# A change to a kernel

A Trainium2 kernel in raw Bass. Each change is traced through the code before it is run; then its result is given, and at the end why.

## The inputs

From the reference program:

~~~python
D_MODEL = 1024
BATCH = 1
SEQ = 1024
DEPTH = 1
N_ATTN_HEADS = 8
HEAD_DIM = 64
ATTN_WIDTH = N_ATTN_HEADS * HEAD_DIM
CONV_GROUPS = 8
CONV_WIDTH = 512
CONV_K = 3
D_FF = 4 * D_MODEL
PLE_DIM = 256
Q_BLOCK = 128
EPS = 1e-6
SPLIT_SIZES = (ATTN_WIDTH, ATTN_WIDTH, ATTN_WIDTH, CONV_WIDTH, CONV_WIDTH, CONV_WIDTH, D_MODEL, D_MODEL)
SPLIT_POINTS = tuple(int(v) for v in np.cumsum(SPLIT_SIZES)[:-1])
D_IN = sum(SPLIT_SIZES)
DEPTH_2 = 2
N_MEM = 256
BLOCK_Q = 128
MIX_WIDTH = D_MODEL
MEM_WIDTH = D_MODEL // 4
MAIN_WIDTH = MIX_WIDTH - MEM_WIDTH
MEM_HEADS = 4
MEM_DIM = MEM_WIDTH // MEM_HEADS
MLA_V = 64
MLA_HEADS = MAIN_WIDTH // MLA_V
MLA_NOPE = 64
MLA_ROPE = 32
MLA_QK = MLA_NOPE + MLA_ROPE
Q_LORA = 384
KV_LORA = 256
ROPE_THETA = 10000.0
MAX_POS_OFFSET = 4096
FOX_DIM = 64
FOX_HEADS = MAIN_WIDTH // FOX_DIM
N_A = (DEPTH_2 + 1) // 2
N_B = DEPTH_2 // 2
A_IN = Q_LORA + KV_LORA + MLA_ROPE + MEM_WIDTH + MIX_WIDTH
_drawn_inputs = setup_inputs
def setup_inputs(seed=0):
    out = dict(first_inputs(seed))
    for name, value in second_inputs(seed + 1).items():
        if name != "x":
            out[name + "_2"] = value
    return out
def setup_inputs(seed=0):
    import zlib
    import numpy as np
    out = dict(_drawn_inputs(seed))
    spreads = {}
    factors = {'g_ple': 8.0,
     'norm_pre_2': 5.145,
     'norm_post_2': 7.744,
     'mem_norm_2': 8.0,
     'q_norm_a_2': 8.0,
     'kv_norm_a_2': 8.0}
    for name, (base, spread) in spreads.items():
        noise = np.random.default_rng([zlib.crc32(name.encode()), seed]).standard_normal(out[name].shape)
        drawn = base * np.exp(spread * noise) if base else spread * noise
        out[name] = __import__('jax').numpy.asarray(drawn.astype(out[name].dtype))
    for name, factor in factors.items():
        out[name] = (out[name] * factor).astype(out[name].dtype)
    return out
~~~

## The kernel

This version passes the check below. Parts that the changes do not touch are left out, as marked.

~~~python
from contextlib import ExitStack
import numpy as np
import concourse.bass as bass
from concourse import mybir
F32 = mybir.dt.float32
F32R = mybir.dt.float32r
I32 = mybir.dt.int32
ALU = mybir.AluOpType
ACT = mybir.ActivationFunctionType
AX = mybir.AxisListType
P = 128
S = 1024
D = 1024
KT = D // P
HALF = 512
N_MEM = 256
EPS = 1e-6
SB_PAIRS = 4
# ... lines 19 to 25 left out
SCALE_MLA = 96.0 ** -0.5
# ... lines 27 to 38 left out
V_QN, V_KVN = 80, 83
# ... lines 40 to 47 left out
TOTAL_SLABS = sum(N_SLABS.values())
class Tally:
    def __init__(self):
        self.counts = {}
    def now(self, what):
        return self.counts.get(what if isinstance(what, str) else id(what), 0)
    def take(self, what, k=1):
        before = self.now(what)
        self.counts[what if isinstance(what, str) else id(what)] = before + k
        return before
    def next(self, what, k=1):
        return self.take(what, k) + k
def program(nc, wall, vecs, consts, xt, pt, memt, pos, spill_x, spill_o, spill_out, spill_gate, out):
    ctx = ExitStack()
    def sb(name, shape, dt):
        return ctx.enter_context(nc.sbuf_tensor(name, shape, dt))
    def sem(name):
        return ctx.enter_context(nc.semaphore(name))
# ... lines 66 to 75 left out
    wh = sb("wh", [P, 2, KT, P], F32R)
    wl = sb("wl", [P, 2, KT, P], F32R)
    with nc.sbuf_tensor("xold_t", [P, KT, S], F32) as xold_t, nc.sbuf_tensor("z_t", [P, KT, S], F32) as z_t:
        pass
    with ExitStack() as second:
        qa2_h, qa2_l, ka2_h, ka2_l = (second.enter_context(nc.sbuf_tensor(n, [P, S], F32R))
# ... lines 82 to 86 left out
    hh = sb("hh", [P, KT, S], F32R)
    hl = sb("hl", [P, KT, S], F32R)
# ... lines 89 to 92 left out
    def at(unit, name, shape, dt, extra=0):
        with ExitStack() as s:
            if unit or extra:
                s.enter_context(nc.sbuf_tensor(name + "_below", [P, unit * UNIT // 4 + extra // 4], F32))
            t = s.enter_context(nc.sbuf_tensor(name, shape, dt))
        return t
# ... lines 99 to 129 left out
    row_sb = at(26, "row_sb", [P, S], F32)
    fr, ff = at(24, "fr", [P, S], F32), at(25, "ff", [P, S], F32)
    p_t = at(16, "p_t", [P, 2, S], F32)
    p_h, p_l = at(20, "p_h", [P, 2, S], F32R), at(16, "p_l", [P, 2, S], F32R)
    pp = [at(u, f"pp{u}", [P, S], F32)[:, :] for u in (18, 19, 22, 23)] + [y_t[:, k, :] for k in range(4)]
    pg = [at(u, f"pg{u}", [P, S], F32) for u in (20, 12)]
# ... lines 136 to 141 stand in the diff
    km_l = [at(18 + 2 * i, f"km_l{i}", [P, 2, N_MEM], F32R, 2048) for i in range(2)]
    vm_h = [at(19 + 2 * i, f"vm_h{i}", [P, 2, 2 * P], F32R) for i in range(2)]
    vm_l = [at(19 + 2 * i, f"vm_l{i}", [P, 2, 2 * P], F32R, 2048) for i in range(2)]
    prob = [[at(16, "prob00", [P, S], F32), at(17, "prob01", [P, S], F32)],
            [at(22, "prob10", [P, S], F32), at(23, "prob11", [P, S], F32)]]
    pt_h = [at(24 + i, f"pt_h{i}", [P, HALF], F32R) for i in range(2)]
# ... lines 148 to 150 left out
    cq_t, ckv_t = at(3, "cq_t", [P, 3, S], F32), at(6, "ckv_t", [P, 2, S], F32)
    cq_h, cq_l = at(0, "cq_h", [P, 3, S], F32R), at(8, "cq_l", [P, 3, S], F32R)
    ckv_h, ckv_l = at(11, "ckv_h", [P, 2, S], F32R), at(13, "ckv_l", [P, 2, S], F32R)
    qa_h, qa_l = at(3, "qa_h", [P, S], F32R), at(4, "qa_l", [P, S], F32R)
    ka_h, ka_l = at(5, "ka_h", [P, S], F32R), at(6, "ka_l", [P, S], F32R)
# ... lines 156 to 162 left out
    trig = at(18, "trig", [P, S], F32)
    qf = at(19, "qf", [P, S], F32)
# ... lines 165 to 176 left out
    gt, gt_late = ([at(u + i, f"gt{u + i}", [P, S], F32) for i in range(2)] for u in (1, 16))
    go = [at(22 + i, f"go{i}", [P, S], F32) for i in range(4)]
    ps = ctx.enter_context(nc.psum_tensor("ps", [P, 2, S], F32))
# ... lines 180 to 182 left out
    init_in, p_in, m_in, pos_in, xold_in = map(sem, ("init_in", "p_in", "m_in", "pos_in", "xold_in"))
    x_in = [sem(f"x_in{k}") for k in range(KT)]
    raw_in, out_in = [sem(f"raw_in{i}") for i in range(2)], [sem(f"out_in{i}") for i in range(4)]
    ot_out, spill_done, end_out = map(sem, ("ot_out", "spill_done", "end_out"))
    w_high, w_split, slab_begun, work_done = map(sem, ("w_high", "w_split", "slab_begun", "work_done"))
    work_free = [sem(f"work_free{i}") for i in range(2)]
    act_end, dve_end, act_chain, dve_chain = map(sem, ("act_end", "dve_end", "act_chain", "dve_chain"))
    const_ready = sem("const_ready")
    high_ready, tile_ready, tile_split = map(sem, ("high_ready", "tile_ready", "tile_split"))
    sq_ready, sq_used, rt_ready, rs_ready = map(sem, ("sq_ready", "sq_used", "rt_ready", "rs_ready"))
    msq_ready, macc_ready, mstat_done = map(sem, ("msq_ready", "macc_ready", "mstat_done"))
    nt_ready, nh_ready, norm_ready = map(sem, ("nt_ready", "nh_ready", "norm_ready"))
    upd_ready, final_ready = map(sem, ("upd_ready", "final_ready"))
    ln_ready, sp_ready, sph_ready, spl_ready = map(sem, ("ln_ready", "sp_ready", "sph_ready", "spl_ready"))
    tri_done, d_ready, pwh_ready, pwl_ready = map(sem, ("tri_done", "d_ready", "pwh_ready", "pwl_ready"))
    av_done, oh_ready, o_ready = map(sem, ("av_done", "oh_ready", "o_ready"))
    abs_ready, ea_ready, pw_ready, rest_done = map(sem, ("abs_ready", "ea_ready", "pw_ready", "rest_done"))
    z_done, z_free, piece_done, piece_free = map(sem, ("z_done", "z_free", "piece_done", "piece_free"))
    op_left, o_in = map(sem, ("op_left", "o_in"))
# ... lines 202 to 207 stand in the diff
    ls_ready, inv_ready, ot_made = map(sem, ("ls_ready", "inv_ready", "ot_made"))
    q_done, kv_done, vt_done = map(sem, ("q_done", "kv_done", "vt_done"))
    qh_ready, ql_ready, kvf_ready, kh_ready, kl_ready, vh_ready, vl_ready = \
        map(sem, ("qh_ready", "ql_ready", "kvf_ready", "kh_ready", "kl_ready", "vh_ready", "vl_ready"))
    fox_ready, fpiece_done, fpiece_free = map(sem, ("fox_ready", "fpiece_done", "fpiece_free"))
    fq_ready, fk_ready, fbias_ready, fqx_ready, fkx_ready, fvh_ready, fvl_ready = \
        map(sem, ("fq_ready", "fk_ready", "fbias_ready", "fqx_ready", "fkx_ready", "fvh_ready", "fvl_ready"))
    gate_out, gate_in = [sem(f"gate_out{i}") for i in range(2)], sem("gate_in")
    silu_ready = sem("silu_ready")
    block = ctx.enter_context(nc.Block())
    def barrier(eng, t, me):
        eng.drain().then_inc(me, 1)
        n = t.next("end")
        eng.wait_ge(act_end, n)
        eng.wait_ge(dve_end, n)
    SB_UNITS = []
# ... lines 224 to 256 left out
    HEAD_TILES = [(c, kb, max(kb * P - c * HALF, 0)) for c in range(2) for kb in range(4 * c + 4)]
# ... lines 258 to 265 left out
    FOX_PARTS = {a + i: (piece, *ks) for a, piece in ((0, "v"), (9, "q"), (16, "k"))
# ... lines 267 to 305 left out
    def _(pool):
        def split(s, slab_words):
            loaded, begun, high = slab_words
            pool.wait_ge(raw_in[s], loaded)
            if begun is not None:
                pool.wait_ge(slab_begun, begun)
            pool.tensor_tensor(wh[:, s, :, :], raw[:, s, :, :], ones.unsqueeze(1).broadcast_to([P, KT, P]), ALU.mult).then_inc(w_high, 1)
            pool.wait_ge(w_high, high)
            pool.tensor_tensor(wl[:, s, :, :], raw[:, s, :, :], wh[:, s, :, :].bitcast(F32), ALU.subtract).then_inc(w_split, 1)
# ... lines 315 to 319 left out
        if TOTAL_SLABS % 2:
            last = TOTAL_SLABS - 1
            split(0, (8 * last + 16, last, last + 1))
    @block.tensor
    def _(pe):
        t = Tally()
        def work():
            w = t.take("work")
            if w >= 2:
                pe.wait_ge(work_free[w % 2], w // 2)
            return w, w % 2
        def evacuated(w):
            pe.wait_ge(work_free[w % 2], w // 2 + 1)
        def slab():
            s = t.take("slab")
            pe.wait_ge(w_split, s + 1)
            t.fresh = True
            return s % 2
        def proj(w, sl, ks, rh, rl, n=S, ready=None, read=None):
            halves = [(a, min(a + HALF, n)) for a in range(0, n, HALF)]
            for i, k in enumerate(ks):
                if ready:
                    ready(i)
                for j, (lw, r) in enumerate(((wh, rh), (wh, rl), (wl, rh))):
                    for a, b in halves:
                        m = pe.matmul(ps[:, w, a:b], lw[:, sl, k, :], r[:, i, a:b],
                                      start=(i == 0 and j == 0), stop=(i == len(ks) - 1 and j == 2))
                        if t.fresh:
                            m.then_inc(slab_begun, 1)
                            t.fresh = False
                if read is not None and k != ks[-1]:
                    m.then_inc(read, 1)
            m.then_inc(work_done, 1)
        def product(ks, rh, rl, n=S, ready=None, sl=None, read=None):
            sl = slab() if sl is None else sl
# ... lines 355 to 389 stand in the diff
                m = pe.transpose(ps[:, slot, j * P:(j + 1) * P], src[:, j * P:(j + 1) * P], ident)
                if j == 0 and slab_next:
                    m.then_inc(slab_begun, 1)
            m.then_inc(work_done, 1)
            return w
        def clear_sums(bank):
            pe.matmul(ob[:, bank, 0:8], zero_r[:, :].bitcast(F32), ones[:, 0:8], start=True, stop=True, skip_group_check=True)
        def column_sums(src, n, bank):
            for j in range(n // P):
                m = pe.matmul(ob[:, bank, j:j + 1], src[:, j * P:(j + 1) * P], ones[:, 0:1],
                              start=False, stop=True, skip_group_check=True)
            return m
        def square_sums(k, ktiles, n, bank=0):
            pe.wait_ge(sq_ready, t.next(sq_ready))
            if k == 0:
                clear_sums(bank)
            column_sums(sq[t.take("sq") % 2], n, bank).then_inc(sq_used, 1)
        def tile_sums(ktiles, n, bank=0):
# ... lines 408 to 410 left out
            if ktiles > 2:
                pe.wait_ge(sq_used, first + ktiles - 1)
                column_sums(acc if ktiles == KT else cq_acc, n, bank)
            for i in range(first + max(ktiles - 1, 0) if ktiles > 2 else first, first + ktiles):
                pe.wait_ge(sq_ready, i + 1)
                column_sums(sq[i % 2], n, bank).then_inc(sq_used, 1)
        def sums_so_far(ktiles, late, bank=0):
# ... lines 418 to 420 left out
            pe.wait_ge(sq_used, t.sq_first + ktiles - late)
            column_sums(acc, S, bank)
        def late_sum(k, bank=0):
            pe.wait_ge(sq_ready, t.sq_first + k + 1)
            column_sums(sq[(t.sq_first + k) % 2], S, bank).then_inc(sq_used, 1)
        def with_late_sums(wait_tile, bank=0):
            def ready(k):
                if k == KT - 2:
                    sums_so_far(KT, 2, bank)
                elif k == KT - 1:
                    late_sum(KT - 2, bank)
                    late_sum(KT - 1, bank)
                wait_tile(k)
            return ready
        def norm_row(n, slab_next=False):
            pe.wait_ge(rs_ready, t.next(rs_ready))
            for j in range(n // P):
                m = pe.transpose(row[:, j * P:(j + 1) * P], rs[:, j:j + 1].broadcast_to([P, P]), ident)
                if j == 0 and slab_next:
                    m.then_inc(slab_begun, 1)
            m.then_inc(row_done, 1)
# ... lines 442 to 448 left out
        def norm_tiles(ktiles):
            base = t.take(norm_ready, ktiles)
            return lambda i: pe.wait_ge(norm_ready, base + i + 1)
# ... lines 452 to 454 left out
        ready = norm_tiles(KT)
# ... lines 456 to 483 left out
        def logits(u):
            pair, chunk, kb, first, n = SB_UNITS[u]
# ... lines 486 to 507 left out
        def av(u):
            pair, chunk, kb, first, n = SB_UNITS[u]
# ... lines 510 to 523 left out
        two_products(hh, hl, ready, begun=False)
# ... lines 525 to 551 left out
        for m in range(KT):
            product(range(KT), hh, hl)
            product(range(KT), hh, hl)
            sl = slab()
            product(range(4), o_h, o_l, sl=sl, ready=(lambda i: pe.wait_ge(o_in, 32)) if m == 0 else None)
# ... lines 557 to 562 left out
        ready = from_split(KT)
        with_sums(lambda m: product(range(KT), hh, hl, ready=ready if m == 0 else None))
        norm_row(S, slab_next=True)
        split_ready = norm_tiles(KT)
        def ready(k):
            square_sums(k, KT, S)
            split_ready(k)
        nch = FF // FF_CHUNK
        for c in range(nch + 1):
# ... lines 572 to 577 left out
            if c > 0:
                b = t.take(tile_split, 2)
                for q in range(2):
                    sl = slab()
                    for m in range(4):
                        product([2 * m, 2 * m + 1], f_h[(c - 1) % 2], f_l[(c - 1) % 2], sl=sl,
                                ready=(lambda i: pe.wait_ge(tile_split, b + i + 1)) if q == m == 0 else None)
        ready = from_split(2)
        for m in range(KT):
            if m % 4 == 0:
                sl = slab()
            product([2 * (m % 4), 2 * (m % 4) + 1], p_h, p_l, sl=sl, ready=ready)
            ready = None
            if m == 0:
                tile_sums(KT, S)
# ... lines 593 to 599 stand in the diff
            if m == 2:
                pe.wait_ge(macc_ready, 1)
                clear_sums(1)
                column_sums(m_acc, N_MEM, 1).then_inc(mstat_done, 1)
        mready, ready = norm_tiles(KT), norm_tiles(KT)
        product(range(KT), hh, hl, ready=with_late_sums(ready))
        product(range(KT), hh, hl, ready=lambda i: norm_row(S) if i == 1 else None)
        for layer in range(2):
# ... lines 608 to 615 stand in the diff
                keys = keys_of(c)
                w, slot = work()
                q0 = c * 256 + qi * P
                q, k = q_of(h), k_of(h)
                parts = [(q[0], k[0], rows), (q[0], k[1], rows), (q[1], k[0], rows)]
                parts = [(l[0:rows, q0:q0 + P], r, n_rows) for l, r, n_rows in parts]
                if bias:
                    if qi == 0:
                        pe.wait_ge(ahead_ready, t.next(ahead_ready))
                    parts.append((bias[0][:, q0:q0 + P], bias[1], P))
                for a, b in widths(keys):
                    masked = causal and b == keys
                    for j, (l, r, n_rows) in enumerate(parts):
# ... lines 629 to 633 left out
                m.then_inc(work_done, 1)
            def turn(n, j):
                if j == 0:
                    pe.wait_ge(pn_ready, t.next(pn_ready, 2))
# ... lines 638 to 640 left out
                for kbl in range(2):
                    for qi in range(2):
                        kb = 2 * j + kbl
# ... lines 644 to 647 left out
            def values(n, g, j):
# ... lines 649 to 654 left out
                last = j == keys_of(c) // 256 - 1
                for kbl in range(2):
                    kb = 2 * j + kbl
# ... lines 658 to 680 left out
        def memory_attention(layer, ready):
            if layer:
                two_products(hh, hl, ready)
            attend(4, MEMORY[layer], lambda piece, group: product(range(KT), hh, hl),
                   lambda h: [q[:, h % 2, :] for q in pads[h // 2]], lambda h: (km_h[layer][:, h // 2, :], km_l[layer][:, h // 2, :]),
                   lambda h, kb: (vm_h[layer][:, kb, h * 64:h * 64 + 64], vm_l[layer][:, kb, h * 64:h * 64 + 64]),
                   P, lambda c: N_MEM, False)
        def gates():
            for m in range(KT):
                product(range(KT), hh, hl)
        def output(two):
            ready = from_split(KT)
            if two:
                pe.matmul(aux[:, 0, 0:8], zero_r[:, :].bitcast(F32), ones[:, 0:8], start=True, stop=True,
                          skip_group_check=True).then_inc(slab_begun, 1)
                two_products(y_h, y_l, ready)
            for m in range(2 if two else 0, KT):
                product(range(KT), y_h, y_l, ready=ready if m == 0 else None)
            tile_sums(KT, S)
# ... lines 700 to 714 stand in the diff
        neg_q = neg_r[:, 0, 0:P]
        def latent_product(sl, ks, first, last, rh, rl, at_k):
            for k in ks:
                for j, (lw, r) in enumerate(((wh, rh), (wh, rl), (wl, rh))):
                    for a in (0, HALF):
                        m = pe.matmul(ps[:, 1, a:a + HALF], lw[:, sl, k, :], r[:, k - at_k, a:a + HALF],
                                      start=(k == first and j == 0), stop=(k == last and j == 2))
                        if t.fresh:
                            m.then_inc(slab_begun, 1)
                            t.fresh = False
# ... lines 725 to 735 left out
        def latent_kv(h):
# ... lines 737 to 741 left out
            latent_product(state["slab"], [3, 4], 3, 4, ckv_h, ckv_l, 3).then_inc(kv_done, 1)
# ... lines 743 to 747 left out
        def softmax(heads, max_operands, max_ready, parts, parts_ready, value_operands, value_ready, dgs):
# ... lines 749 to 761 left out
            def scores(u):
                h, i = divmod(u, N_HT)
                c, kb, n0 = HEAD_TILES[i]
# ... lines 765 to 779 left out
            def values(u):
                h, i = divmod(u, N_HT)
                c, kb, n0 = HEAD_TILES[i]
                g, last = 2 * h + c, kb == 4 * c + 3
# ... lines 784 to 829 left out
        norm_stats(KT, S, slab_next=True)
        ready = norm_tiles(KT)
# ... lines 832 to 864 left out
        maximum, scores, values = softmax(
            heads, lambda h: (fqb[h % 2], fkb[h % 2]), fox_max_ready,
            lambda h: [(fkb[h % 2], fqb[h % 2]), (fkx[h % 2], fqx[h % 2])], fox_parts_ready,
            lambda h, kb: (fv1[h % 2][:, kb, :], fvl[:, h % 2, kb, :]), lambda h: pe.wait_ge(fvl_ready, h + 1), fdg)
        for piece in ("q", "k", "v", "vt"):
            fox_part(piece, 0, KT, 0)
        for step in range(-FOX_AHEAD, heads * N_HT + AV_LAG):
# ... lines 872 to 877 left out
            part, pair = fox_step(step, FOX_PARTS)
# ... lines 879 to 887 left out
    LO, HI = slice(0, 64), slice(64, P)
    @block.scalar
    def _(act):
        t = Tally()
        def work():
            w = t.take("work")
            act.wait_ge(work_done, w + 1)
            return w, w % 2
        def skip(n=1):
            t.take("work", n)
        def evacuated(w):
            act.wait_ge(work_free[w % 2], w // 2 + 1)
        def chain(ins):
            ins.then_inc(act_chain, 1)
            act.wait_ge(act_chain, t.next(act_chain))
        def copy(out_, in_, scale=1.0):
            return act.activation(out_, in_, ACT.Copy, scale=scale)
        def take_out(dst, func=ACT.Copy, n=S, **kw):
            w, slot = work()
            act.activation(dst, ps[:, slot, 0:n], func, **kw).then_inc(work_free[slot], 1)
            return w
        def square(src, n=S):
            i = t.take(sq_used)
# ... lines 911 to 918 stand in the diff
                if ready:
                    ready(k)
                square(src[:, k, :], n)
            roots(n, d)
        def take_out_with_square(dst):
            w, slot = work()
            square(ps[:, slot, :])
            copy(dst, ps[:, slot, :]).then_inc(work_free[slot], 1)
        def norm_tiles(ktiles, n, dst, between=None, tmp=nt):
            for k in range(ktiles):
                act.wait_ge(nt_ready, t.next(nt_ready))
                copy(dst[:, k, :], tmp[k % 2][:, 0:n]).then_inc(nh_ready, 1)
                if between:
                    between(k)
# ... lines 933 to 935 left out
        def q_pair(q):
            w, slot = work()
            copy(q[LO, 0, :], ps[LO, slot, :], SCALE_64)
            copy(q[HI, 1, :], ps[HI, slot, :], SCALE_64).then_inc(high_ready, 1)
# ... lines 940 to 943 left out
        def sb_take(piece, pair, slot, free):
            if piece == "q":
                q = pads[pair % 2][0]
                copy(q[LO, 0, :], ps[LO, slot, :], SCALE_64)
                copy(q[HI, 1, :], ps[HI, slot, :], SCALE_64).then_inc(high_ready, 1)
            elif piece == "k":
                copy(ks[pair % 2][0][:, :], ps[:, slot, :]).then_inc(high_ready, 1)
            elif piece == "v":
                copy(vts[pair % 2][:, :], ps[:, slot, :]).then_inc(free, 1)
            else:
                copy(vs[pair % 2][0][:, :, :], ps[:, slot, :].rearrange("p (k f) -> p k f", k=8)).then_inc(high_ready, 1)
# ... lines 955 to 1007 left out
        for part in range(2):
# ... lines 1009 to 1037 left out
        for c in range(nch + 1):
# ... lines 1039 to 1049 left out
            elif c == nch:
                act.wait_ge(work_done, t.now("work"))
                act.dma_start(p_t[:, :, :], pt.rearrange("(k p) s -> p k s", p=P)).then_inc(p_in, 16)
                for m in range(KT):
# ... lines 1054 to 1056 left out
                    if m == 2:
                        act.wait_ge(p_in, 16)
                        for k in range(2):
                            copy(p_h[:, k, :], p_t[:, k, :]).then_inc(high_ready, 1)
# ... lines 1061 to 1063 left out
        for k, projected in enumerate(((1, 2), (3, 4), (5,), (6,), (7,), (), (), ())):
# ... lines 1065 to 1068 left out
            act.activation(hh[:, k, :], x_t[:, k, :], ACT.Identity, scale=vcol(V_PLE + k)).then_inc(nh_ready, 1)
# ... lines 1070 to 1075 left out
        def a_high(k):
            if k < KT - 1:
                act.wait_ge(gate_tile, k + 1)
            act.activation(hh[:, k, :], x_t[:, k, :], ACT.Identity, scale=vcol(V_PRE2 + k)).then_inc(nh_ready, 1)
# ... lines 1080 to 1102 left out
        square(x_t[:, KT - 1, :])
        spilled = [0]
        def spill():
            act.dma_start(spill_x, x_t[:, :, :]).then_inc(spill_done, 16)
            spilled[0] += 16
        spill()
        roots(S, D)
        def q_high(i):
            w = t.take("work")
            evacuated(w)
# ... lines 1113 to 1128 stand in the diff
                g = t.take("pt")
                act.wait_ge(pt_done, g + 1)
                copy(pt_h[g % 2][:, :], aux[:, g % 2, :]).then_inc(pth_ready, 1)
            for now, before, piece, following in attention_steps(heads, pieces):
                groups = keys_of(before % 4) // 256 if before is not None else 0
                for i in range(2):
                    if i < groups:
                        turned()
                    if now is not None:
                        keys = keys_of(now % 4)
                        w = t.take("work")
                        j = (2 * now + i) % 4
                        act.wait_ge(nm_ready, t.next(nm_ready))
                        act.activation(prob[now % 2][i][:, 0:keys], ps[:, w % 2, 0:keys], ACT.Exp, bias=nm[:, j:j + 1],
# ... lines 1143 to 1147 left out
                if before is not None:
                    h, c = divmod(before, 4)
                    rows = (LO, HI)[h % 2]
                    o = t.take("oa")
                    act.wait_ge(oa_done, o + 1)
                    if c == 0 and h % 2 == 0:
                        if t.now(ot_out) > 0:
                            act.wait_ge(ot_out, t.now(ot_out))
                    copy(ot[rows, c * 256:(c + 1) * 256], ob[0:64, o % 2, 0:256]).then_inc(oa_taken, 1)
                    if c == 3 and h % 2 == 1:
                        act.wait_ge(oa_taken, t.now("oa"))
                        act.dma_start(spill_out[tile_of(h // 2)], ot[:, :]).then_inc(ot_out, 16)
# ... lines 1160 to 1170 left out
        def gate_to_dram(m, tiles=gt):
            i = t.take("gates")
            w = t.take("work")
            evacuated(w)
            act.dma_start(spill_gate[m], tiles[i % 2][:, :]).then_inc(gate_out[i % 2], 16)
        def gates_from_dram():
            for i in range(2):
                act.wait_ge(gate_out[i], 8 * t.now("gates"))
            act.dma_start(gate_t[:, :, :], spill_gate.rearrange("k p s -> p k s")).then_inc(gate_in, 16)
        def gates_and_output(gates_here):
            barrier(act, t, act_end)
            act.wait_ge(ot_out, t.now(ot_out))
# ... lines 1183 to 1187 left out
            def residual():
                act.wait_ge(spill_done, spilled[0])
                act.dma_start(xold_t[:, :, :], spill_x).then_inc(xold_in, 16)
            if gates_here:
                for m in range(KT):
                    if m > 0:
                        act.wait_ge(tile_ready, base + m)
                    last = take_out(gt_late[m % 2][:, :], ACT.Silu)
                    if m > 0:
                        copy(y_h[:, m - 1, :], gt_late[(m - 1) % 2][:, :]).then_inc(high_ready, 1)
# ... lines 1198 to 1200 left out
                copy(y_h[:, KT - 1, :], gt_late[(KT - 1) % 2][:, :]).then_inc(high_ready, 1)
                act.wait_ge(work_done, last + 1)
                residual()
            else:
                residual()
                act.wait_ge(gate_in, 16)
                for m in range(KT + 1):
                    if m < KT:
                        act.activation(gate_t[:, m, :], gate_t[:, m, :], ACT.Silu).then_inc(silu_ready, 1)
                    if m > 0:
                        act.wait_ge(tile_ready, base + m)
                        if m + 3 < KT:
                            fetch(m + 3)
                        copy(y_h[:, m - 1, :], gate_t[:, m - 1, :]).then_inc(high_ready, 1)
            for m in range(KT):
                take_out_with_square(z_t[:, m, :])
# ... lines 1217 to 1244 stand in the diff
            act.wait_ge(q_done, h + 1)
            if h > 0:
                act.wait_ge(ql_ready, h)
            copy(qf[LO, :], ps[LO, 1, :], SCALE_MLA).then_inc(qn_ready, 1)
        def latent_q_high(h):
            act.wait_ge(qn_ready, h + 1)
            act.wait_ge(rope_ready, h + 1)
            copy(qa[h % 2][0][:, :], qf[:, :]).then_inc(qh_ready, 1)
# ... lines 1253 to 1264 left out
        def softmax(heads, lead, dgs, sums):
# ... lines 1266 to 1288 left out
            def log_sum(u):
# ... lines 1290 to 1293 left out
                act.activation(dst, ob[HI, g % 2, :], ACT.Ln).then_inc(ls_ready, 1)
# ... lines 1295 to 1298 left out
            def tile(step):
                done = step - AV_LAG - 1
                if 0 <= step < heads * N_HT:
                    exponential(step)
                if last_of_chunk(done, heads):
                    log_sum(done)
                if 0 <= step < heads * N_HT:
                    high_part(step)
                mh, mi = maximum_of(step, lead, heads) if step >= -lead else (None, None)
                if mh is not None:
                    diagonal(mh, mi)
                if last_of_chunk(done, heads):
                    inverse_sum(done)
# ... lines 1312 to 1329 left out
        ready = updated()
# ... lines 1331 to 1336 left out
        w, slot = work()
# ... lines 1338 to 1360 left out
        def fox_high(what, h):
            pair, rows = h // 2, (LO, HI)[h % 2]
# ... lines 1363 to 1390 left out
    def _(dve):
        t = Tally()
        def work():
            w = t.take("work")
            dve.wait_ge(work_done, w + 1)
            return w, w % 2
        def skip(n=1):
            t.take("work", n)
        def evacuated(w):
            dve.wait_ge(work_free[w % 2], w // 2 + 1)
# ... lines 1401 to 1403 left out
        def chain(ins):
            dve.wait_ge(dve_chain, link(ins))
        def low(dst, src, hi):
            return dve.tensor_tensor(dst, src, hi.bitcast(F32), ALU.subtract)
# ... lines 1408 to 1410 left out
        def norm_row(n, bank=0):
            dve.wait_ge(rt_ready, t.next(rt_ready))
            dve.reciprocal(rs[:, 0:n // P], rt[bank][:, 0:n // P]).then_inc(rs_ready, 1)
            dve.wait_ge(row_done, t.next(row_done))
        def square_adder(ktiles, late=1):
# ... lines 1416 to 1432 left out
        def norm_tiles(src, ktiles, n, gain, hi, lo, between=None, tmp=nt):
            base = t.take(norm_ready, ktiles)
            for k in range(ktiles + 1):
                if k < ktiles:
                    if k >= 2:
                        dve.wait_ge(norm_ready, base + k - 1)
                    dve.scalar_tensor_tensor(out=tmp[k % 2][:, 0:n], in0=src[:, k, :], scalar=vcol(gain + k),
                                                 in1=row[:, 0:n], op0=ALU.mult, op1=ALU.mult).then_inc(nt_ready, 1)
                if k > 0:
                    dve.wait_ge(nh_ready, t.next(nh_ready))
                    low(lo[:, k - 1, :], tmp[(k - 1) % 2][:, 0:n], hi[:, k - 1, :]).then_inc(norm_ready, 1)
                    if between:
                        between(k - 1)
        def norm(src, ktiles, n, gain, hi, lo, bank=0):
            norm_row(n, bank)
            norm_tiles(src, ktiles, n, gain, hi, lo)
        def update(ysrc, xsrc, dst, gain, ready=upd_ready, low_part=None, squares=None):
            norm_row(S)
            before = None
            for k in range(KT + 1):
                if k < KT:
                    now = link(dve.scalar_tensor_tensor(out=ysrc[:, k, :], in0=ysrc[:, k, :], scalar=vcol(gain + k),
# ... lines 1455 to 1502 left out
        for step in range(NU + 4):
            a, m, b = step, step - 1, step - 2
            if 0 <= b < NU:
                pair, chunk, kb, first, n = SB_UNITS[b]
# ... lines 1507 to 1519 left out
            if a < NU:
                pair, chunk, kb, first, n = SB_UNITS[a]
# ... lines 1522 to 1592 left out
        update(y_t, x_t, x_t, V_POST, low_part=low_part)
# ... lines 1594 to 1602 left out
        for c in range(nch + 1):
# ... lines 1604 to 1612 left out
            elif c > 1:
                if c == nch:
                    squares = square_adder(KT)
                for m in range(KT):
# ... lines 1617 to 1620 left out
                    if c == nch and m == 4:
                        for k in range(2):
                            dve.wait_ge(high_ready, t.next(high_ready))
                            low(p_l[:, k, :], p_t[:, k, :], p_h[:, k, :]).then_inc(tile_split, 1)
            if c < nch:
                up_low(c, 1)
        def ple_low(k, gain=V_PLE):
            dve.wait_ge(nh_ready, t.next(nh_ready))
            dve.scalar_tensor_tensor(out=hl[:, k, :], in0=x_t[:, k, :], scalar=vcol(gain + k),
                                     in1=hh[:, k, :].bitcast(F32), op0=ALU.mult, op1=ALU.subtract).then_inc(norm_ready, 1)
        t.take(norm_ready, KT)
        update(y_t, x_t, x_t, V_POSTMLP, low_part=ple_low, squares=square_adder(KT, 2))
# ... lines 1633 to 1636 left out
        def ple_scaled(m):
# ... lines 1638 to 1640 left out
            dve.tensor_tensor(pg[m % 2][:, :], ps[:, slot, :], ple_row[:, :], ALU.mult).then_inc(work_free[slot], 1)
# ... lines 1642 to 1667 left out
        norm_row(S)
        chain(dve.tensor_copy(a_row[:, :], row[:, :]))
        def q_scaled(n):
            w, slot = work()
            for h, rows in ((0, LO), (1, HI)):
                i = dve.scalar_tensor_tensor(out=q_f[n][rows, h, :], in0=ps[rows, slot, :], scalar=SCALE_64,
                                             in1=a_row[rows, :], op0=ALU.mult, op1=ALU.mult)
            i.then_inc(work_free[slot], 1)
            dve.wait_ge(high_ready, t.next(high_ready))
# ... lines 1677 to 1685 stand in the diff
                        ps[:, slot, 0:N_MEM].rearrange("p (k f) -> p k f", k=2), slot)
# ... lines 1687 to 1693 stand in the diff
                w, slot = work()
                i = (2 * n + qi) % 4
                dve.tensor_reduce(nm[:, i:i + 1], ps[:, slot, 0:keys_of(n % 4)], AX.X, ALU.max, negate=True).then_inc(nm_ready, 1)
                return w
            def normed(n, qi, w):
                i = (2 * n + qi) % 4
                evacuated(w)
                chain(dve.reciprocal(rinv[:, i:i + 1], rsum[:, i:i + 1]))
                p = prob[n % 2][qi][:, 0:keys_of(n % 4)]
                dve.tensor_scalar(p, p, rinv[:, i:i + 1], None, ALU.mult).then_inc(pn_ready, 1)
            def turned():
                g = t.take("pt")
                dve.wait_ge(pth_ready, t.next(pth_ready))
                low(pt_l[g % 2][:, :], aux[:, g % 2, :], pt_h[g % 2][:, :]).then_inc(ptl_ready, 1)
            for now, before, piece, following in attention_steps(heads, pieces):
                groups = keys_of(before % 4) // 256 if before is not None else 0
                ws = []
# ... lines 1711 to 1728 left out
        def scaled_out(dst):
            w, slot = work()
            dve.tensor_tensor(dst, ps[:, slot, :], a_row[:, :], ALU.mult).then_inc(work_free[slot], 1)
# ... lines 1732 to 1743 left out
        def gates_and_output(gain, ready, gates_here):
            barrier(dve, t, dve_end)
            n_out = t.take("out_use", KT) // 4
            for m in range(KT):
# ... lines 1748 to 1755 left out
                dve.tensor_tensor(g, g, go[m % 4][:, :], ALU.mult).then_inc(tile_ready, 1)
                dve.wait_ge(high_ready, t.next(high_ready))
                low(y_l[:, m, :], g, y_h[:, m, :]).then_inc(tile_split, 1)
            skip(KT)
            add_squares(KT)
            dve.wait_ge(xold_in, 32 if gain == V_POST2 else 48)
            squares = square_adder(KT) if ready is upd_ready else None
            update(z_t, xold_t, x_t, gain, ready, squares=squares)
        def rope(slot, dst):
            chain(dve.tensor_tensor(dst[64:96, :], ps[64:96, slot, :], trig[64:96, :], ALU.mult))
            chain(dve.tensor_tensor(ps[64:96, slot, :], ps[96:P, slot, :], trig[96:P, :], ALU.mult))
# ... lines 1767 to 1774 stand in the diff
        a0, a1, a2 = (a[HI, :] for a in ang)
        chain(dve.tensor_copy(a0, posi[HI, :]))
        chain(dve.tensor_scalar(a1, a0, ccol(C_INV, HI), None, ALU.mult))
        chain(dve.tensor_scalar(a2, a1, 1.0 / (2 * np.pi), None, ALU.mult))
        chain(dve.tensor_scalar(a2, a2, ccol(C_OFF, HI), None, ALU.add))
        chain(dve.tensor_scalar(a2, a2, 12582912.0, None, ALU.add))
        chain(dve.tensor_scalar(a2, a2, -12582912.0, None, ALU.add))
# ... lines 1782 to 1784 left out
        c3 = float(np.float32(turn - c1 - c2))
        for c in (c1, c2, c3):
            chain(dve.scalar_tensor_tensor(out=a1, in0=a2, scalar=-c, in1=a1, op0=ALU.mult, op1=ALU.add))
        chain(dve.tensor_scalar(a1, a1, ccol(C_SHIFT, HI), None, ALU.add))
        dve.tensor_scalar(a1, a1, 3.1415925, -3.1415925, ALU.min, ALU.max).then_inc(table_ready, 1)
# ... lines 1790 to 1810 stand in the diff
            dve.wait_ge(q_done, h + 1)
            dve.tensor_tensor(qf[HI, :], ps[HI, 1, :], trig[HI, :], ALU.mult).then_inc(rope_ready, 1)
        def latent_q_low(h):
            dve.wait_ge(qh_ready, h + 1)
            low(qa[h % 2][1][:, :], qf[:, :], qa[h % 2][0][:, :]).then_inc(ql_ready, 1)
        def latent_k_low(h):
            dve.wait_ge(kh_ready, h + 1)
            low(ka[h % 2][1][LO, :], kvf[LO, :], ka[h % 2][0][LO, :]).then_inc(kl_ready, 1)
        def latent_v_low(h):
            dve.wait_ge(vh_ready, h + 1)
            low(vl[h % 2][:, :, :], ps[:, 1, :].rearrange("p (k f) -> p k f", k=8)[:, :, 64:P],
                v1[h % 2][:, :, 0:64]).then_inc(vl_ready, 1)
        parts = {2: latent_rope, 4: latent_q_low, 6: latent_k_low, 7: latent_v_low}
        def softmax(heads, lead, sums, sent):
# ... lines 1825 to 1831 left out
            def low_part(u):
# ... lines 1833 to 1836 left out
                low(px_l[u % 4][:, n0:HALF], px[u % 4][:, n0:HALF], px_h[u % 4][:, n0:HALF]).then_inc(pl_ready, 1)
            def tile(step):
                mh, mi = maximum_of(step, lead, heads) if step >= -lead else (None, None)
                if mh is not None:
                    maximum(mh, mi)
                if 0 <= step < heads * N_HT:
                    low_part(step)
            def weighted(step):
# ... lines 1845 to 1849 left out
                g, rows = 2 * h + c, (LO, HI)[h % 2]
                dve.wait_ge(inv_ready, G + g + 1)
                if g % 4 == 0:
                    dve.wait_ge(ot_out, sent + 16 * (g // 4))
                dve.tensor_tensor(ot[rows, c * HALF:(c + 1) * HALF], ob[0:64, g % 2, :], sums[g % 2][rows, :],
                                  ALU.mult).then_inc(ot_made, 1)
# ... lines 1856 to 1875 left out
        chain(dve.scalar_tensor_tensor(out=fe[:, :], in0=fx[:, :], scalar=0.0, in1=fe[:, :], op0=ALU.min, op1=ALU.subtract))
        chain(dve.tensor_tensor_scan(out=fx[:, :], data0=fone[:, :], data1=fe[:, :], initial=0.0, op0=ALU.mult, op1=ALU.add))
# ... lines 1878 to 1881 left out
        chain(dve.scalar_tensor_tensor(out=fq_base[:, :], in0=fe[:, :], scalar=ccol(C_QL), in1=fq_base[:, :],
                                       op0=ALU.mult, op1=ALU.add))
        chain(dve.tensor_scalar(fx[:, :], fsum_f, ccol(C_KH), ccol(C_KONE), ALU.mult, ALU.add))
        for kb, rows in ((fkb[0], HI), (fkb[1], LO)):
# ... lines 1886 to 1892 left out
        def fox_low(what, h):
            pair, rows, other = h // 2, (LO, HI)[h % 2], (HI, LO)[h % 2]
# ... lines 1895 to 1926 left out
    for at, a, b in cols:
        full[:, at:at + b - a] = w[:, a:b]
    return full
def weight_stream(w_in, w_attn_out, w_conv_out, w_o, w_up, w_down, w_ple_gate, w_ple_proj, w_mem_kv,
                  w_out, w_in_a, w_q_up_a, w_kv_up_a, w_in_b):
    slabs = []
# ... lines 1933 to 1952 left out
    for layer in range(2):
# ... lines 1954 to 1973 left out
    for at, g in gains:
# ... lines 1975 to 1983 left out
    before = i[:, None] < i[None, :]
# ... lines 1985 to 2006 left out
def kernel(**inputs):
# ... lines 2008 to 2025 left out
    args = [nc.dram_tensor(n, v.shape, mybir.dt.from_np(v.dtype), kind="ExternalInput").ap() for n, v in arrays.items()]
    args.append(nc.dram_tensor("spill_x", [P, KT, S], F32).ap())
    args.append(nc.dram_tensor("spill_o", [SB_PAIRS, P, 2, S], F32).ap())
    args.append(nc.dram_tensor("spill_out", [KT, P, S], F32).ap())
    args.append(nc.dram_tensor("spill_gate", [KT, P, S], F32).ap())
    args.append(nc.dram_tensor("out_t", [D, S], F32, kind="ExternalOutput").ap())
# ... lines 2032 to 2034 left out
~~~

## The check

Each version is built for the chip and then run in the instruction-level simulator with its race detector on. The run must end, and the outputs must be finite and agree with the reference within bounds. A version can fail by a data race, a semaphore race, a deadlock, NaN or inf, wrong values, a read of memory that it has not written, or a refusal by the build. The simulator fills memory that was never written with NaN and refuses most reads of bytes that still belong to an earlier tile.

## Change 1, to the kernel above

~~~diff
--- before.py
+++ after.py
@@ -136,6 +136,7 @@
     ple_row = at(21, "ple_row", [P, S], F32)
     m_t = at(16, "m_t", [P, KT, N_MEM], F32)
     m_h, m_l = at(16, "m_h", [P, KT, N_MEM], F32R), at(22, "m_l", [P, KT, N_MEM], F32R)
+    mv = [at(1, f"mv{i}", [P, N_MEM], F32, 1024 * i) for i in range(2)]
     mnt = [at(14, f"mnt{i}", [P, N_MEM], F32, 1024 * i) for i in range(2)]
     m_sq, m_acc = at(14, "m_sq", [P, KT, N_MEM], F32), at(13, "m_acc", [P, N_MEM], F32)
     km_h = [at(18 + 2 * i, f"km_h{i}", [P, 2, N_MEM], F32R) for i in range(2)]
@@ -202,6 +203,7 @@
     nm_ready, pn_ready, pt_done = map(sem, ("nm_ready", "pn_ready", "pt_done"))
     pth_ready, ptl_ready, oa_done, oa_taken = map(sem, ("pth_ready", "ptl_ready", "oa_done", "oa_taken"))
     table_ready, sin_ready, qn_ready, rope_ready = map(sem, ("table_ready", "sin_ready", "qn_ready", "rope_ready"))
+    rope_made = sem("rope_made")
     row_done, ple_ready, gate_tile = map(sem, ("row_done", "ple_ready", "gate_tile"))
     mx_done, mx_free, dg_ready = map(sem, ("mx_done", "mx_free", "dg_ready"))
     st_done, ex_ready, ph_ready, pl_ready, at_done = map(sem, ("st_done", "ex_ready", "ph_ready", "pl_ready", "at_done"))
@@ -355,35 +357,36 @@
             w, slot = work()
             proj(slot, sl, ks, rh, rl, n, ready, read)
             return w
-        def memory_values():
-            sl = slab()
-            w, slot = work()
-            for kb in range(2):
-                rows = slice(kb * P, (kb + 1) * P)
-                for k in range(KT):
-                    for j, (l, r) in enumerate(((m_h, wh), (m_l, wh), (m_h, wl))):
-                        m = pe.matmul(ps[:, slot, rows], l[:, k, rows], r[:, sl, k, :],
+        def two_products(rh, rl, ready, begun=True, between=None, lead=0):
+            if not lead:
+                slabs, slots = [slab(), slab()], [work()[1], work()[1]]
+            else:
+                slabs, slots = [slab()], [work()[1]]
+            t.fresh = False
+            def tile(i, k):
+                for j, (lw, r) in enumerate(((wh, rh), (wh, rl), (wl, rh))):
+                    for a in (0, HALF):
+                        m = pe.matmul(ps[:, slots[i], a:a + HALF], lw[:, slabs[i], k, :], r[:, k, a:a + HALF],
                                       start=(k == 0 and j == 0), stop=(k == KT - 1 and j == 2))
-                        if t.fresh:
+                        if j == a == 0 and k == (0, KT - 1)[i] and (i == 1 or not begun):
                             m.then_inc(slab_begun, 1)
-                            t.fresh = False
-            m.then_inc(work_done, 1)
-        def two_products(rh, rl, ready, begun=True, between=None):
-            slabs, slots = [slab(), slab()], [work()[1], work()[1]]
-            t.fresh = False
-            for k in range(KT):
+                if k == KT - 1:
+                    m.then_inc(work_done, 1)
+                    if between and i == 0:
+                        between()
+            for k in range(lead):
+                ready(k)
+                tile(0, k)
+            if lead:
+                slabs.append(slab())
+                slots.append(work()[1])
+                t.fresh = False
+            for k in range(lead):
+                tile(1, k)
+            for k in range(lead, KT):
                 ready(k)
                 for i in range(2):
-                    for j, (lw, r) in enumerate(((wh, rh), (wh, rl), (wl, rh))):
-                        for a in (0, HALF):
-                            m = pe.matmul(ps[:, slots[i], a:a + HALF], lw[:, slabs[i], k, :], r[:, k, a:a + HALF],
-                                          start=(k == 0 and j == 0), stop=(k == KT - 1 and j == 2))
-                            if j == a == 0 and k == (0, KT - 1)[i] and (i == 1 or not begun):
-                                m.then_inc(slab_begun, 1)
-                    if k == KT - 1:
-                        m.then_inc(work_done, 1)
-                        if between and i == 0:
-                            between()
+                    tile(i, k)
         def transposes(src, n, slab_next=False):
             w, slot = work()
             for j in range(n):
@@ -593,7 +596,7 @@
                 ready = lambda i: norm_row(S) if i else None
         pe.matmul(ob[:, 1, 0:8], zero_r[:, :].bitcast(F32), ones[:, 0:8], start=True, stop=True,
                   skip_group_check=True).then_inc(slab_begun, 1)
-        two_products(hh, hl, with_late_sums(norm_tiles(KT)), between=lambda: norm_row(S))
+        two_products(hh, hl, with_late_sums(norm_tiles(KT)), between=lambda: norm_row(S), lead=3)
         for m in range(2, KT):
             product(range(KT), hh, hl, ready=(lambda i: norm_row(N_MEM) if i == 5 else None) if m == 4 else None,
                     read=gate_tile if m == KT - 1 else None)
@@ -608,8 +611,10 @@
             for j in range(2):
                 product(range(KT), m_h, m_l, n=N_MEM, ready=mready)
                 mready = None
+            ws = [product(range(KT), m_h, m_l, n=N_MEM) for j in range(2)]
             for j in range(2):
-                memory_values()
+                evacuated(ws[j])
+                transposes(mv[j], 2)
         def attend(heads, pieces, project, q_of, k_of, v_of, rows, keys_of, causal, bias=None):
             def scores(n, qi):
                 h, c = divmod(n, 4)
@@ -700,15 +705,12 @@
             norm_row(S)
         memory_attention(0, None)
         product(range(KT), hh, hl)
+        product(range(KT), hh, hl)
         tile_sums(3, S, 0)
+        readyq, readykv = norm_tiles(3), norm_tiles(2)
+        product(range(KT), hh, hl, ready=lambda i: norm_row(S) if i == 1 else None)
         tile_sums(2, S, 1)
-        product(range(KT), hh, hl)
-        norm_row(S)
-        readyq = norm_tiles(3)
-        product(range(KT), hh, hl)
-        norm_row(S)
-        readykv = norm_tiles(2)
-        product(range(KT), hh, hl)
+        product(range(KT), hh, hl, ready=lambda i: norm_row(S) if i == 2 else None)
         state = {}
         for w in (t.now("work") - 2, t.now("work") - 1):
             evacuated(w)
@@ -911,8 +913,8 @@
             if i >= 2:
                 act.wait_ge(sq_used, i - 1)
             act.activation(sq[i % 2][:, 0:n], src, ACT.Square).then_inc(sq_ready, 1)
-        def roots(n, d, bank=0):
-            act.wait_ge(sq_used, t.now(sq_used))
+        def roots(n, d, bank=0, late=0):
+            act.wait_ge(sq_used, t.now(sq_used) - late)
             act.activation(rt[bank][:, 0:n // P], ob[:, bank, 0:n // P], ACT.Sqrt, bias=ccol(C_EPS), scale=1.0 / d).then_inc(rt_ready, 1)
         def norm_stats(src, ktiles, n, d, ready=None):
             for k in range(ktiles):
@@ -1113,16 +1115,20 @@
             copy(pads[i][0][LO, 0, :], q_f[i][LO, 0, :])
             copy(pads[i][0][HI, 1, :], q_f[i][HI, 1, :]).then_inc(high_ready, 1)
         def memory_out(i):
-            layer, j = i // 4, i % 2
+            layer, part, j = i // 6, i % 6 // 2, i % 2
+            if part == 1:
+                take_out(mv[j][:, :], n=N_MEM)
+                return
             w, slot = work()
-            if i % 4 < 2:
+            if part == 0:
                 out_ = copy(km_h[layer][:, j, :], ps[:, slot, 0:N_MEM])
             else:
                 out_ = copy(vm_h[layer][:, :, j * P:(j + 1) * P], ps[:, slot, 0:N_MEM].rearrange("p (k f) -> p k f", k=2))
             out_.then_inc(high_ready, 1)
         for i in range(2):
             q_high(i)
-        for i in range(8):
+        act.wait_ge(spill_done, spilled[0])
+        for i in range(12):
             memory_out(i)
         def attend(heads, pieces, project, keys_of, tile_of, ot):
             def turned():
@@ -1217,28 +1223,28 @@
             roots(S, D)
         act.wait_ge(spill_done, spilled[0])
         memory_attention(0)
-        barrier(act, t, act_end)
         act.dma_start(posi[HI, :], pos.partition_broadcast(64)).then_inc(pos_in, 16)
         for k in range(3):
-            if k == 2:
-                gate_to_dram(5, gt_late)
             square(cq_t[:, k, :])
-        roots(S, 384, 0)
-        for k in range(2):
-            square(ckv_t[:, k, :])
-        roots(S, 256, 1)
+        square(ckv_t[:, 0, :])
+        gate_to_dram(5, gt_late)
+        skip()
         act.wait_ge(table_ready, 1)
         act.activation(trig[HI, :], ang[1][HI, :], ACT.Sin).then_inc(sin_ready, 1)
-        skip()
+        roots(S, 384, 0, late=1)
+        square(ckv_t[:, 1, :])
+        act.wait_ge(ot_out, 32)
         norm_tiles(3, S, cq_h)
         gate_to_dram(6, gt_late)
+        roots(S, 256, 1)
         norm_tiles(2, S, ckv_h)
+        act.wait_ge(rope_made, 1)
+        def rope_high(high):
+            copy(high[64:96, :], qf[64:96, :])
+            copy(high[96:P, :], qf[64:96, :]).then_inc(high_ready, 1)
+        rope_high(ka_h)
         gate_to_dram(7, gt_late)
-        barrier(act, t, act_end)
-        for high in (ka_h, ka2_h):
-            copy(high[64:96, :], qf[64:96, :])
-            last = copy(high[96:P, :], qf[64:96, :])
-        last.then_inc(high_ready, 1)
+        rope_high(ka2_h)
         gates_from_dram()
         act.preload_act_table_set("natural_log_exp_and_others")
         def latent_q_nope(h):
@@ -1677,9 +1683,12 @@
             for h, rows in ((0, LO), (1, HI)):
                 low(pads[n][1][rows, h, :], q_f[n][rows, h, :], pads[n][0][rows, h, :])
         def memory_out(i):
-            layer, j = i // 4, i % 2
+            layer, part, j = i // 6, i % 6 // 2, i % 2
+            if part == 1:
+                skip()
+                return
             w, slot = work()
-            if i % 4 < 2:
+            if part == 0:
                 low_out(km_l[layer][:, j, :], km_h[layer][:, j, :], ps[:, slot, 0:N_MEM], slot)
             else:
                 low_out(vm_l[layer][:, :, j * P:(j + 1) * P], vm_h[layer][:, :, j * P:(j + 1) * P],
@@ -1687,7 +1696,7 @@
         for i in range(2):
             zero_pads(pads[i])
             q_scaled(i)
-        for i in range(8):
+        for i in range(12):
             memory_out(i)
         def attend(heads, pieces, project, keys_of):
             def maximum(n, qi):
@@ -1767,8 +1776,6 @@
             return dve.tensor_tensor(dst[64:96, :], ps[64:96, slot, :], dst[64:96, :], ALU.add)
         dve.wait_ge(spill_done, 16)
         memory_attention(0)
-        barrier(dve, t, dve_end)
-        dve.wait_ge(ot_out, 32)
         add_squares(3)
         t.take("sq", 2)
         dve.wait_ge(pos_in, 16)
@@ -1790,21 +1797,21 @@
         gate_scaled(5, gt_late)
         w, slot = work()
         chain(dve.tensor_tensor(ps[HI, slot, :], ps[HI, slot, :], a_row[HI, :], ALU.mult))
-        norm(cq_t, 3, S, V_QN, cq_h, cq_l)
         dve.wait_ge(sin_ready, t.next(sin_ready))
         chain(dve.tensor_scalar(trig[96:P, :], trig[96:P, :], ccol(C_SIGN, slice(96, P)), None, ALU.mult))
         rope(slot, qf).then_inc(work_free[slot], 1)
+        evacuated(w)
+        dve.tensor_scalar(trig[HI, :], trig[HI, :], SCALE_MLA, None, ALU.mult).then_inc(rope_made, 1)
+        norm(cq_t, 3, S, V_QN, cq_h, cq_l)
         gate_scaled(6, gt_late)
         norm(ckv_t, 2, S, V_KVN, ckv_h, ckv_l, 1)
+        def rope_low(high, rest):
+            dve.wait_ge(high_ready, t.next(high_ready))
+            low(rest[64:96, :], qf[64:96, :], high[64:96, :])
+            return low(rest[96:P, :], qf[64:96, :], high[64:96, :])
+        rope_low(ka_h, ka_l)
         gate_scaled(7, gt_late)
-        evacuated(w)
-        dve.tensor_scalar(trig[HI, :], trig[HI, :], SCALE_MLA, None, ALU.mult)
-        barrier(dve, t, dve_end)
-        dve.wait_ge(high_ready, t.next(high_ready))
-        for high, rest in ((ka_h, ka_l), (ka2_h, ka2_l)):
-            low(rest[64:96, :], qf[64:96, :], high[64:96, :])
-            last = low(rest[96:P, :], qf[64:96, :], high[64:96, :])
-        chain(last)
+        chain(rope_low(ka2_h, ka2_l))
         for v in v1:
             dve.memset(v[:, :, 64:P].bitcast(F32), 1.0)
         def latent_rope(h):
~~~

### Trace

**Step 1. Hunks in order.**
- `mv` is two F32 `[P, N_MEM]` tiles, at unit 1 plus 0 and plus 1024 bytes. A semaphore `rope_made` is added.
- PE: `memory_values` is removed and `two_products` gains `lead`. The PLE-era call uses `lead=3`.
- PE memory loop: per layer it now has 2 K products, 2 V products into `ps[:, slot, 0:256]`, and 2 transposes of `mv[j]`.
- PE tail: products, `tile_sums(3)`, `tile_sums(2)` and `norm_row` are reordered (`ob` banks 0 and 1, `row`).
- ACT: `roots(late=)`, `memory_out` over 12 works, an earlier `spill_done` wait, a new tail order with two barriers gone, `ot_out` now waited on here, and `rope_high` twice.
- DVE: `memory_out` over 12 with `skip`, two barriers and the `ot_out` wait gone, rope before the cq norm, and `rope_low` twice.

**Step 2. `two_products` with lead=3, slab counts.** Let the slabs be s and s+1. The dummy `pe.matmul(ob[:, 1, 0:8] ...).then_inc(slab_begun, 1)` announces s. Tiles (0,0), (0,1), (0,2) run, then `slabs.append(slab())` waits for `w_split` s+2. Can Pool produce it? Following the printed `split(0, (8 * last + 16, last, last + 1))`, slab s+1 needs `slab_begun` s+1, which the dummy supplied. There is no cycle.
Next come (1,0), (1,1), (1,2), then k=3..7 alternating. The inc for s+1 sits on i=1, k=7, j=a=0. At that point tile (0,7) is issued in full, and matmuls complete in program order, so slab s is free. `ready(k)` is called once per k, 0..7, so sums at 6 and 7 still fire. `between()` follows `work_done` of i=0 at k=7, as before. The inc at j=a=0 and the final `m.then_inc(work_done, 1)` are on different matmuls.

**Step 3. PSUM groups there.** Slots hold two banks each, one per half, so interleaving i=0 and i=1 never puts two open groups in one bank. `start` is at k=0, j=0 for each, and `stop` at k=7, j=2.

**Step 4. Is the V arithmetic the same?** Old: lhsT = memory, moving = weights, giving [key, feature]. New: lhsT = weights, moving = memory, giving [feature, key] with n=256, using the same three high/low terms. `transposes(mv[j], 2)` puts block kb in columns kb*128..kb*128+127 as [key, feature]. ACT and DVE read this with `rearrange("p (k f) -> p k f", k=2)`, matching. The transpose is F32 in and F32 out with `ident`, legal from SBUF to PSUM.

**Step 5. Work numbering, memory loop.** Let the first work be w. Layer 0: K0=w, K1=w+1, V0=w+2, V1=w+3, T0=w+4, T1=w+5. With `i % 6 // 2`, i=0,1 is part 0, 2,3 is part 1, 4,5 is part 2; i=6 starts layer 1 and i=11 is T1 of layer 1. In part 1 ACT does `take_out`, which incs `work_free`, and DVE only skips. In parts 0 and 2 `low_out` receives the slot, as before. Each work has one release. Slabs stay four per layer.
PE reads `mv[0]` after `evacuated(ws[0])`, which ACT's completed write raises. Layer 1's rewrite waits for `work_done` of its V product, which follows the transposes. The two incrementers of one `work_free` are separated by PE's own wait and `work_done`.

**Step 6. Who owns unit 1?** `gt` also sits at units 1 and 2. Units in that range were evidently x_t, since ACT and DVE wait for `spill_done` before attention. The new `act.wait_ge(spill_done, spilled[0])` precedes the first `mv` write and covers the DMA read. The last compute reads of x_t made hh/hl, which PE has consumed by then. `gt[0]` is written by DVE after its twelfth `memory_out`, which waits for the last transpose. `q_f` is written before any DVE spill wait, so it should lie elsewhere; its address is left out.

**Step 7. Squares without barriers.** Let b be the base count. ACT squares c0, c1, c2, v0; v0 (index b+3) waits for `sq_used` b+2, its buffer's previous reader c1. PE `tile_sums(3)` waits b+2, then c2 raises b+3. `roots(..., late=1)` has b+4 taken and waits b+3, so `ob` bank 0 is complete; v0's sum comes later on PE in bank 1, a different bank. v1 waits b+3, c2's release. `roots(S, 256, 1)` waits b+5. The counts are exact.
Do the squares see DVE's cq_t and ckv_t? `scaled_out` releases `work_free`, PE reuses that slot, and later `work_done`/`oa_done` reach ACT. The exact piece list is left out.

**Step 8. Deadlock walk, works g5, rope, g6, g7 = v..v+3.**
- PE: v, v+1, sums(3), v+2 with `norm_row` at i=1, sums(2), v+3 with `norm_row` at i=2.
- DVE: squares, angles, `table_ready`, g5, waits `sin_ready`, rope frees v+1, `rope_made`, cq norm.
- ACT: gate 5 to DRAM (DVE g5 done), Sin, roots 0, v1 square, cq tiles.

PE's v+2 needs only v freed. Its `norm_row` needs `rs_ready`, hence roots 0, hence sums(3), already issued. Then DVE g6 uses v+2, ACT passes gate 6 and runs roots 1 (sums(2) is behind v+2). DVE reciprocal feeds `norm_row` in v+3, whose slot rope freed. ckv tiles follow, then rope_high/rope_low ka, g7, and ka2. No wait points backwards. PE takes norm bases as 3 then 2, DVE's order.

**Step 9. Aliases in the tail.**
- `ka_h` (unit 5) lies over `cq_t[:, 2]`. ACT writes it after both norms' `nt_ready`, so DVE's reads are over.
- `ka_l` (unit 6) lies over `ckv_t[:, 0]`. DVE writes it after its own norm, and ACT's square is long past.
- `ka2_h` is allocated where hh may start, still streamed by g7. `rope_high(ka2_h)` stands after `gate_to_dram(7)`, whose `evacuated(w)` implies the product ended.
- `trig` and `qf` (18, 19) cover layer 0's memory keys and values. ACT passed the last `oa_done`. DVE passes `pos_in`, issued after that.

**Step 10. Rope handover.** DVE waits `evacuated(w)` after rope, then `rope_made`, so ACT's `qf` reads are ordered. The trig scaling follows rope's reads. ACT incs `high_ready` twice and DVE takes it twice. `qf` is rewritten by DVE only after both lows.

**Step 11. Lost waits.** Each engine drops two barriers, so the "end" counts stay equal. `ot_out` 32 moved from DVE to ACT before `cq_h`. Does DVE write ot's bytes earlier, through `ang`? Addresses of ot, ang and posi are left out. The printed spill wait for ot fits a place in the x_t range, and units 1 to 7 hold gt, cq_t and ckv_t, leaving unit 0 under `cq_h`; the new wait guards that. Gate DMAs from gt against `cq_h` had no barrier guard before either, since the drain of ACT or DVE in `barrier` does not await DMA. `gates_from_dram` now lacks the second barrier, but ACT has waited for g7's evacuation, and DVE's only remaining work is the low part of ka2.

**Step 12. Weighing.** No fault was found in the printed lines. The riskiest new access is ACT writing `ka2_h` and `cq_h` without barriers, closed by `evacuated(w)` in `gate_to_dram(7)` and by `act.wait_ge(ot_out, 32)`. The residual risk is a data race through an unprinted alias. The forecast is a pass.

Verdict before the run: it passes the check (chance of passing: 80 in 100).

### Result

The version passed the check. It also gave the right result on a Trainium2 chip.

## Why change 1 passed

A near version failed with a data race:

~~~text
RaceCondition: Single-core race (core 0)
WRITE(qf) without proper synchronization with prior op READ(qf) which is DVE instruction #927, but this WRITE is only synchronized with DVE instructions through #925.
Prior Instruction I-23110 : DVE TensorTensor out=[dt.float32r@ka2_l_set+98304:[[1024, 32], [1, 1024]]] in=[dt.float32@qf_set+65536:[[1024, 32], [1, 1024]], dt.float32@ka2_h_set+65536:[[1024, 32], [1, 1024]]] op=AluOpType.subtract 
[cut]
~~~

From that version to this one:

~~~diff
--- before.py
+++ after.py
@@ -1809,8 +1809,8 @@
             dve.wait_ge(high_ready, t.next(high_ready))
             low(rest[64:96, :], qf[64:96, :], high[64:96, :])
-            low(rest[96:P, :], qf[64:96, :], high[64:96, :])
+            return low(rest[96:P, :], qf[64:96, :], high[64:96, :])
         rope_low(ka_h, ka_l)
         gate_scaled(7, gt_late)
-        rope_low(ka2_h, ka2_l)
+        chain(rope_low(ka2_h, ka2_l))
         for v in v1:
             dve.memset(v[:, :, 64:P].bitcast(F32), 1.0)
~~~

The easiest break is the reuse of `qf`. `rope_low` reads `qf[64:96, :]`, and the head loop later writes it through `dve.tensor_tensor(qf[HI, :], ps[HI, 1, :], trig[HI, :], ALU.mult)`, also on DVE. `high_ready` and `q_done` are raised by other engines and here do not cover DVE's own reads in `rope_low(ka2_h, ka2_l)`. `chain(rope_low(ka2_h, ka2_l))` makes DVE wait on `dve_chain` for the last low; the old kernel had `chain(last)` there.

The near version dropped that wait. Its message names DVE #927: output `ka2_l` at 98304 / 1024 = partition 96, and `qf` read at 65536 / 1024 = partition 64 over 32 partitions. That is the second low of `rope_low(ka2_h, ka2_l)`. The later write was synchronized only through #925. The writer is cut; likely it is the `latent_rope` write, since ACT's printed head-loop write goes to `qf[LO, :]`. The `return` and `chain` restore the wait.

The deciding rule, that a DVE write needs proper synchronization (a wait or an explicit drain) with DVE's earlier read of the same bytes, comes from the message. The Trainium skill's Vector page says that the DRAIN between ops does not make a same-engine read-after-write safe; it does not settle this write-after-read, and the near version's effect on a chip is not run.

The trace in hindsight. The forecast was right, but its reasons missed the deciding wait. Step 10 met the risk and closed it with "`qf` is rewritten by DVE only after both lows". That is issue order; completion is ensured by `chain(rope_low(ka2_h, ka2_l))`, which no step quotes.

Step 6 is false in "The last compute reads of x_t made hh/hl": ACT's `square(x_t[:, KT - 1, :])` comes later, covered by the `sq_used` wait in `roots`. Step 11 is false in "DVE's only remaining work is the low part of ka2": the `v1` memsets follow.

Steps 6, 7, 9 and 11 leaned on left-out addresses or pieces. The pass shows that the checker found no race there. The square counts b+3 and b+5 and the order in step 8 recount correctly.

To carry over. When a change moves or splits the last readers of a buffer that the same VectorE later rewrites, check that a wait of VectorE or an explicit drain still covers the last read; issue order, and waits that reached only through #925, did not satisfy the race detector here.
